# A change to a kernel

A Trainium2 kernel in raw Bass. Each change is traced through the code before it is run; then its result is given, and at the end why.

## The inputs

From the reference program:

~~~python
D_MODEL = 1024
BATCH = 1
SEQ = 512
DEPTH = 1
N_ATTN_HEADS = 8
ATTN_HEAD_DIM = 64
ATTN_WIDTH = N_ATTN_HEADS * ATTN_HEAD_DIM
N_REC_HEADS = 4
REC_HEAD_DIM = 128
REC_WIDTH = N_REC_HEADS * REC_HEAD_DIM
D_MIX = ATTN_WIDTH + REC_WIDTH
IN_COLS = 3 * ATTN_WIDTH + N_ATTN_HEADS + 4 * REC_WIDTH
SPLIT_POINTS = (ATTN_WIDTH, 2 * ATTN_WIDTH, 3 * ATTN_WIDTH,
                3 * ATTN_WIDTH + N_ATTN_HEADS,
                3 * ATTN_WIDTH + N_ATTN_HEADS + REC_WIDTH,
                3 * ATTN_WIDTH + N_ATTN_HEADS + 2 * REC_WIDTH,
                3 * ATTN_WIDTH + N_ATTN_HEADS + 3 * REC_WIDTH)
D_FF = 2816
CONV_WIDTH = 3
FOX_BLOCK = 128
HGRN_CHUNK = 64
LN_EPS = 1e-5
RMS_EPS = 1e-6
DEEPNORM_ALPHA = (2.0 * DEPTH) ** 0.25
DEEPNORM_BETA = (8.0 * DEPTH) ** -0.25
GRID_W = 64
CTX_LEN = 256
HEAD_DIM = 64
NA_HEADS = 8
NA_WIDTH = NA_HEADS * HEAD_DIM
NA_WIN_H = 8
NA_WIN_W = 16
HY_WIDTH = D_MODEL // 2
HY_ORDER = 2
HY_SHORT = 3
HY_EMB = 33
HY_FFN = 64
def setup_inputs(seed=0):
    out = dict(first_inputs(seed))
    for name, value in second_inputs(seed + 1).items():
        if name != "x":
            out[name + "_2"] = value
    return out
def setup_inputs(seed=0):
    import zlib
    import numpy as np
    out = dict(_drawn_inputs(seed))
    spreads = {}
    factors = {'fox_f_bias': 2.877,
     'fox_norm_g': 2.912,
     'hgrn_norm_g': 5.23,
     'conv_b': 8.0,
     'norm1_g_2': 6.816,
     'norm2_g_2': 32.992,
     'na_rpb_2': 64.0,
     'hy_conv_b_2': 3.938,
     'hy_sin_freq_2': 3.057,
     'final_g_2': 7.89}
    for name, (base, spread) in spreads.items():
        noise = np.random.default_rng([zlib.crc32(name.encode()), seed]).standard_normal(out[name].shape)
        drawn = base * np.exp(spread * noise) if base else spread * noise
        out[name] = __import__('jax').numpy.asarray(drawn.astype(out[name].dtype))
    for name, factor in factors.items():
        out[name] = (out[name] * factor).astype(out[name].dtype)
    return out
~~~

## The kernel

This version passes the check below. Parts that the changes do not touch are left out, as marked.

~~~python
from collections import deque
from contextlib import ExitStack
import numpy as np
import concourse.bass as bass
from concourse import mybir
F32 = mybir.dt.float32
F32R = mybir.dt.float32r
I32 = mybir.dt.int32
ALU = mybir.AluOpType
ACT = mybir.ActivationFunctionType
AX = mybir.AxisListType
P = 128
S = 512
D = 1024
# ... lines 15 to 20 left out
PCOLS = {}
# ... lines 22 to 27 left out
        PCOLS[name] = at
        at += n
    return at
NPC = _cols()
# ... lines 32 to 64 left out
        self.free = deque((t, list(free)) for t in tiles)
    def take(self):
        return self.free.popleft()
    def give(self, tile, *toks):
        self.free.append((tile, list(toks)))
def build(nc, ins, out, debug=None):
    ctx = ExitStack()
    with ctx:
        count = [0]
        def sb(name, shape, dt=F32, st=ctx):
            count[0] += 1
            return st.enter_context(nc.sbuf_tensor(f"{name}_{count[0]}", shape, dt))
        def sem(name):
            count[0] += 1
            return ctx.enter_context(nc.semaphore(f"{name}_{count[0]}"))
        def dram(name, shape):
            return nc.dram_tensor(name, shape, F32, kind="Internal").ap()
        PE, AC, VE, PO, SP = (Queue(sem(n)) for n in ("pe", "act", "dve", "pool", "sp"))
        def load(q, dst, src, *waits):
            s = sem("ld")
            return q.dma(lambda e: e.dma_start(dst, src), s, 16, *waits)
        stores = []
        def store(q, dst, src, *waits):
            t = load(q, dst, src, *waits)
            stores.append(t)
            return t
        def dump(name, ap, *toks):
            if debug and name in debug:
                store(PO, debug[name], ap, *toks)
        def bar():
            return [PE.last(), AC.last(), VE.last(), PO.last()]
        banks = Ring([ctx.enter_context(nc.psum_tensor(f"ps{i}", [P, 512], F32)) for i in range(8)])
        X = sb("X", [P, 4, D])
        NRAW, NHL = 3, 2
        raw = [sb("raw", [P, 2048]) for _ in range(NRAW)]
        whi = [sb("whi", [P, 2048], F32R) for _ in range(NHL)]
        wlo = [sb("wlo", [P, 2048], F32R) for _ in range(NHL)]
        pc = sb("pc", [P, NPC])
        ident = sb("ident", [P, P])
# ... lines 104 to 111 stand in the diff
            a = PCOLS[name] + i
            return pc[0:rows, a:a + 1]
        t_pc = load(SP, pc[:, :], ins["pc"])
        t_id = load(SP, ident[:, :], ins["ident"])
        t_tri = load(SP, tri[:, :], ins["tri"])
        t_ones = VE(lambda e: e.memset(onesf[:, :], 1.0))
        t_eps = [VE(lambda e: e.memset(eps[:, 0:1], 1e-5)), VE(lambda e: e.memset(eps[:, 1:2], 1e-6))]
        plan = []
        def plan_n(name, n, kind="w"):
            for i in range(n):
# ... lines 122 to 136 stand in the diff
        for j in range(2):
            plan.append(("w", ins["w_nao"][j]))
            plan.append(("w", ins["w_hyo"][j]))
        plan_n("w_out", 4)
        for j in range(11):
            plan.append(("w", ins["ffn_w1"][j]))
            plan.append(("w", ins["ffn_w3"][j]))
        plan_n("ffn_w2", 11)
        raw_sem = [sem(f"raw{i}") for i in range(NRAW)]
        raw_free = {i: [] for i in range(-NRAW, 0)}
        issued = [0]
        def pump():
            while issued[0] < len(plan) and issued[0] - NRAW in raw_free:
                i = issued[0]
                slot = i % NRAW
                src, dst = plan[i][1], raw[slot][:, :]
                SP.dma(lambda e, a=dst, b=src: e.dma_start(a, b), raw_sem[slot], 0, raw_free[i - NRAW])
                issued[0] += 1
        def raw_tok(i):
            return (raw_sem[i % NRAW], 16 * (i // NRAW + 1))
        conv_at = [i for i, p_ in enumerate(plan) if p_[0] == "w"]
        ada_at = deque(i for i, p_ in enumerate(plan) if p_[0] == "ada")
        converted = []
        w_done = {-2: [], -1: []}
        def convert():
            j = len(converted)
            i = conv_at[j]
            assert i < issued[0], (i, issued[0])
            r, h, l = raw[i % NRAW], whi[j % NHL], wlo[j % NHL]
            th = AC(lambda e: e.activation(h[:, :], r[:, :], ACT.Copy), raw_tok(i), w_done[j - NHL])
            tl = VE(lambda e: e.tensor_tensor(l[:, :], r[:, :], h[:, :].bitcast(F32), ALU.subtract),
                    raw_tok(i), th, w_done[j - NHL])
            converted.append((h, l, [th, tl]))
# ... lines 170 to 175 stand in the diff
                convert()
            if len(converted) == j + 1 and j + 1 < len(conv_at) and conv_at[j + 1] < issued[0]:
                convert()
            used[0] += 1
            return j, *converted[j]
        def weights_done(j, tok):
            w_done[j] = [tok]
        def ada_chunk():
            i = ada_at.popleft()
            assert i < issued[0]
            return i, raw[i % NRAW], raw_tok(i)
        def ada_done(i, *toks):
            raw_free[i] = list(toks)
            pump()
        pump()
        def split(src, hi, lo, *w):
            th = AC(lambda e: e.activation(hi, src, ACT.Copy), *w)
            tl = VE(lambda e: e.tensor_tensor(lo, src, hi.bitcast(F32), ALU.subtract), *w, th)
            return [th, tl]
# ... lines 195 to 198 left out
        def stats(x, n, *w):
# ... lines 200 to 202 left out
            for t in range(n):
                bs = small[:, 32 + 12 * t:44 + 12 * t]
                a = [VE(lambda e, t=t, c=c, bs=bs: e.bn_stats(bs[:, 6 * c:6 * c + 6], x[:, t, 512 * c:512 * c + 512]), *w)
                     for c in range(2)]
                toks.append(VE(lambda e, t=t, bs=bs: e.bn_aggr(mv[:, t, :], bs.rearrange("p (a b) -> p a b", a=2)), a))
            ts = AC(lambda e: e.activation(rs, mv[:, :, 1], ACT.Sqrt, bias=eps[:, 0:1]), toks, t_eps)
            tr = VE(lambda e: e.reciprocal(rs, rs), ts)
            return mv, rs, tr
        def layer_norm(x, *w):
            mv, rs, tr = stats(x, 4, *w)
            return [VE(lambda e, t=t: e.tensor_scalar(x[:, t, :], x[:, t, :], mv[:, t, 0:1], rs[:, t:t + 1],
                                                      ALU.subtract, ALU.mult), tr) for t in range(4)]
        def rms_rows(x, n, dst, *w):
# ... lines 216 to 219 left out
            tr = VE(lambda e: e.reciprocal(rs, rs), ts)
# ... lines 221 to 236 left out
        def tok_major(nk, rows, xt, ncol, evac, per=4):
            for cg in range(ncol):
                bs = [banks.take() for _ in rows]
                for kg in range(nk // per):
                    j, h, l, tw = weights()
                    for r, (xh, xl, t) in enumerate(rows):
                        b, free = bs[r]
                        def go(e, b=b, t=t, kg=kg, h=h, l=l, xh=xh, xl=xl):
                            for kk in range(per):
                                k = kg * per + kk
                                m = mm3(e, b[:, :], xh[:, k, P * t:P * t + P], xl[:, k, P * t:P * t + P],
                                        h[:, 512 * kk:512 * kk + 512], l[:, 512 * kk:512 * kk + 512],
                                        k == 0, k == nk - 1)
                            return m
# ... lines 251 to 254 left out
        def chan_tile(xh, xl, xt, h, l, tw, m, nk=8, width=256, n=S):
            b, free = banks.take()
            def go(e):
                for k in range(nk):
                    a = k * width + P * m
                    o = mm3(e, b[:, 0:n], h[:, a:a + P], l[:, a:a + P], xh[:, k, 0:n], xl[:, k, 0:n],
                            k == 0, k == nk - 1)
                return o
            return b, PE(go, xt, tw, free)
        def bcast_row(dst, name, i=0, *w):
            return load(PO, dst, bass.AP(ins[name].tensor, D * i, [[0, P], [1, dst.shape[-1]]]), *w)
# ... lines 266 to 268 left out
        def load_tables(st, *w):
            tabs, toks = [], []
            for i in range(2):
                j, h, l, tw = weights()
                th = sb("tabh", [P, 2048], F32R, st)
                tl = sb("tabl", [P, 2048], F32R, st)
# ... lines 275 to 280 left out
        def filters():
            st = ExitStack()
# ... lines 283 to 297 left out
            def sine(b, bias, dst, tp):
# ... lines 299 to 301 left out
                tb = t
# ... lines 303 to 311 left out
            th, tb = sine(b, pcol("hy_b1", 0, 64), hid[0], tp)
# ... lines 313 to 315 left out
            th, tb = sine(b, pcol("hy_b2", 0, 64), hid[1], tp)
# ... lines 317 to 323 left out
            for n in range(2):
                t_pm = []
                for t in range(4):
                    got = []
                    for dr in range(2):
                        b, free = banks.take()
                        col = (2 * dr + n) * 512
# ... lines 331 to 334 left out
                        tv = VE(lambda e, b=b, m=m, di=di: e.tensor_tensor(m[:, :], b[:, :], dec[:, di, :], ALU.mult),
                                tp, t_dec, mf)
                        banks.give(b, tv)
                        if dr == 0 and t == 0:
                            tv = VE(lambda e, m=m, n=n: e.tensor_tensor(m[0:1, :], m[0:1, :], hyb[:, 512 * n:512 * n + 512],
                                                                        ALU.add), tv, t_hyb)
                        got.append((m, tv))
                    (mf_, tf), (mb_, tb_) = got
                    both = []
                    for i, op in ((0, ALU.add), (1, ALU.subtract)):
                        s, sf = sd.take()
                        tq = PO(lambda e, s=s, op=op, a=mf_, c=mb_: e.tensor_tensor(s[:, :], a[:, :], c[:, :], op),
                                tf, tb_, sf)
                        both.append(tq)
                        sp = split(s[:, :], pm[2 * i][:, t, :], pm[2 * i + 1][:, t, :], tq, pm_free)
# ... lines 350 to 353 left out
                for f in range(4):
                    for (thh, tll), pi, slot in ((tc, 0, f), (ts_, 2, 4 + f)):
                        b, free = banks.take()
                        def go(e, b=b, thh=thh, tll=tll, pi=pi, f=f):
                            for t in range(4):
                                a = 512 * t + P * f
                                m = mm3(e, b[:, :], thh[:, a:a + P], tll[:, a:a + P], pm[pi][:, t, :], pm[pi + 1][:, t, :],
                                        t == 0, t == 3)
                            return m
                        tp = PE(go, t_tab, t_pm, free)
                        k, kf = ko.take()
                        tv = VE(lambda e, b=b, k=k: e.tensor_scalar(k[:, :], b[:, :], 2.0 / 1024, None, ALU.mult), tp, kf)
                        banks.give(b, tv)
                        t_kd[n][slot] = load(PO, kd[n, slot], k[:, :], tv)
                        ko.give(k, t_kd[n][slot])
                pm_free = [tp]
            st.close()
            return [t for r in t_kd for t in r]
        kd_all = filters()
        m1 = ExitStack()
# ... lines 374 to 379 stand in the diff
        tmpt = [sb("tmp", [P, 512], F32, xts) for _ in range(4)]
        b0 = bar() + kd_all
        t_bg = bcast_row(bcg[:, :], "rows", 0)
        t_bb = bcast_row(bcb[:, :], "rows", 1)
        t_ln = layer_norm(X, t_x)
        tmp = Ring(tmpt, *b0)
        t_xt, tpl = to_channels(X, 4, xh, xl, lambda k: pcol("ln_emb_g", k), lambda k: pcol("ln_emb_b", k), tmp, t_ln,
                                b0, t_pc)
        t_X = []
        for t in range(4):
            a = PO(lambda e, t=t: e.tensor_tensor(X[:, t, :], X[:, t, :], bcg[:, :], ALU.mult), tpl, t_bg)
            t_X.append(PO(lambda e, t=t: e.tensor_tensor(X[:, t, :], X[:, t, :], bcb[:, :], ALU.add), a, t_bb))
        dump("x1", X[:, :, :], t_X)
        def chan_group(evac, n=2):
            for c in range(n):
# ... lines 395 to 398 left out
                weights_done(j, PE.last())
        t_q = {}
        def act_to(dst, func, scale=1.0):
            def f(i, b, tp):
                t = AC(lambda e: e.activation(dst[:, i, :], b[:, :], func, scale=scale), tp, b0)
                t_q.setdefault(id(dst), []).append(t)
                return t
            return f
        def ve_to(dst):
            def f(i, b, tp):
                t = VE(lambda e: e.tensor_copy(dst[:, i, :], b[:, :]), tp, b0)
                t_q.setdefault(id(dst), []).append(t)
                return t
            return f
        chan_group(act_to(qr, ACT.Silu))
        tok_major(8, [(xh, xl, t) for t in range(4)], t_xt, 1, lambda t, cg, b, tp: banks.give(b, act_to(gr, ACT.Silu)(t, b, tp)))
        def log_sigmoid(b, rows, bias, dst, tp, kdst=None):
# ... lines 416 to 418 left out
            ta = AC(lambda e: e.activation(u, z, ACT.Abs), tz, uf)
            te = AC(lambda e: e.activation(u, u, ACT.Exp, scale=-1.0), ta)
            tl = AC(lambda e: e.activation(u, u, ACT.Ln, bias=1.0), te)
            td = VE(lambda e: e.scalar_tensor_tensor(out=dst, in0=z, scalar=0.0, in1=u, op0=ALU.min, op1=ALU.subtract),
                    tl, b0)
            tk = td
            if kdst is not None:
                t1 = VE(lambda e: e.tensor_scalar(z, z, -1.0, 0.0, ALU.mult, ALU.min), td)
                t2 = VE(lambda e: e.tensor_tensor(z, z, u, ALU.subtract), t1)
                tk = AC(lambda e: e.activation(kdst, z, ACT.Exp), t2, b0)
# ... lines 429 to 432 left out
        b, tp = chan_tile(xh, xl, t_xt, h, l, tw, 0)
# ... lines 434 to 436 left out
        tz, tf, _ = log_sigmoid(b, 8, pcol("fbias", 0, 8), lfa[:, :], tp)
        banks.give(b, tz)
        t8 = PO(lambda e: e.memset(ones5[:, :], 1.0), b0)
        tsc = VE(lambda e: e.tensor_tensor_scan(nca[:, :], ones5[0:8, :], lfa[:, :], 0.0, ALU.mult, ALU.add), tf, t8)
        t_nca = VE(lambda e: e.tensor_scalar(nca[:, :], nca[:, :], -1.0, None, ALU.mult), tsc)
        t_g, t_kr = [], []
        def gate(i, b, tp):
            tz, tf, tk = log_sigmoid(b, P, 0.0, gc[:, i, :], tp, kr[:, i, :])
            for c in range(4):
                a = slice(P * c, P * c + P)
                t_g.append(VE(lambda e, a=a: e.tensor_tensor_scan(gc[:, i, a], ones5[:, a], gc[:, i, a], 0.0,
                                                                  ALU.mult, ALU.add), tf, t8))
# ... lines 449 to 451 left out
        chan_group(act_to(qa, ACT.Copy, 0.125))
        chan_group(ve_to(ka))
        tok_major(8, [(xh, xl, t) for t in range(4)], t_xt, 1, lambda t, cg, b, tp: banks.give(b, ve_to(va)(t, b, tp)))
        tok_major(8, [(xh, xl, t) for t in range(4)], t_xt, 1, lambda t, cg, b, tp: banks.give(b, act_to(vr, ACT.Copy)(t, b, tp)))
        for n_, t_ in (("qr", qr), ("gr", gr), ("qa", qa), ("ka", ka), ("va", va), ("vr", vr)):
            dump(n_, t_[:, :, :], t_q[id(t_)])
# ... lines 458 to 463 stand in the diff
        dd = [sb("dd", [P, 1024], F32, hs) for _ in range(3)]
        xx = [sb("xx", [P, 1024], F32, hs) for _ in range(3)]
        sc = sb("sc", [P, 4, 512], F32, hs)
        b1 = bar()
        t_lvm = load(SP, lvm[:, :, :], ins["levels"], b1)
        gcf, krf, qrf = gc[:, :, :].rearrange("p a b -> p (a b)"), kr[:, :, :].rearrange("p a b -> p (a b)"), \
            qr[:, :, :].rearrange("p a b -> p (a b)")
        tq, tkr, tg = t_q[id(qr)], t_kr, t_g
        t_sc = []
        for hd in range(4):
            b, free = banks.take()
            def go(e, b=b, hd=hd):
                for c in range(4):
                    a = slice(P * c, P * c + P)
                    m = e.matmul(b[:, a], kr[:, hd, a], qr[:, hd, a], start=True, stop=True)
                return m
            tp = PE(go, tkr, tq, free)
            tv = VE(lambda e, b=b, hd=hd: e.tensor_tensor(
                sc[:, hd, :].rearrange("p (a b) -> p a b", a=4), b[:, :].rearrange("p (a b) -> p a b", a=4),
                ident[:, :].unsqueeze(1).broadcast_to([P, 4, P]), ALU.mult), tp, t_id, b1)
# ... lines 484 to 525 stand in the diff
        el = sb("el", [P, 16], F32, hs)
        gl = gcf.rearrange("p (n w) -> p n w", w=P)
        t_el = AC(lambda e: e.activation(el[:, :], gl[:, :, P - 1], ACT.Exp), tg, b1)
        t_qe, t_ke = [], []
        for hp in range(2):
            own = slice(1024 * hp, 1024 * hp + 1024)
            (d_, df), (x_, xf) = dring.take(), xring.take()
            te = AC(lambda e, d_=d_, own=own: e.activation(d_[:, :], gcf[:, own], ACT.Exp), tg, df)
            t1 = VE(lambda e, d_=d_, own=own: e.tensor_tensor(qrf[:, own], d_[:, :], qrf[:, own], ALU.mult),
                    te, tq, t_sc, PE.last())
            t_qe.append(t1)
            dring.give(d_, t1)
            g3 = gl[:, 8 * hp:8 * hp + 8, :]
            t1 = VE(lambda e, x_=x_, g3=g3: e.tensor_tensor(x_[:, :].rearrange("p (n w) -> p n w", w=P),
                                                            g3[:, :, P - 1:P].broadcast_to([P, 8, P]), g3, ALU.subtract),
                    tg, xf)
            te = AC(lambda e, x_=x_: e.activation(x_[:, :], x_[:, :], ACT.Exp), t1)
            t1 = VE(lambda e, x_=x_, own=own: e.tensor_tensor(krf[:, own], x_[:, :], krf[:, own], ALU.mult),
                    te, tkr, t_sc, PE.last(), PO.last())
            t_ke.append(t1)
            xring.give(x_, t1)
        qe, ke = qrf, krf
        t_kt = []
        for hd in range(4):
            b, free = banks.take()
            tp = PE(lambda e, b=b, hd=hd: [e.transpose(b[:, P * c:P * c + P], ke[:, 512 * hd + P * c:512 * hd + P * c + P],
                                                       ident[:, :]) for c in range(3)][-1], t_ke, free)
            tv = AC(lambda e, b=b, hd=hd: e.activation(kt[:, hd, :, :].rearrange("p a b -> p (a b)"), b[:, 0:384], ACT.Copy),
                    tp, b1)
            banks.give(b, tv)
            t_kt.append(tv)
# ... lines 557 to 560 left out
        for c in range(4):
            b, free = banks.take()
            def go(e, b=b, c=c):
                for hd in range(4):
                    a = slice(P * hd, P * hd + P)
                    m = e.matmul(b[:, a], sc[:, hd, P * c:P * c + P], vr[:, c, a], start=True, stop=(c == 0))
                    if c:
                        m = e.matmul(b[:, a], qe[:, 512 * hd + P * c:512 * hd + P * c + P], st8[:, hd, :],
                                     start=False, stop=True)
                return m
# ... lines 571 to 607 left out
        def attention(idx, scores, n, bias_ap, tbias, vblocks, tv_, hcol, dst, b_, done):
            mx, ng, sm, rc = (st4[:, idx, i:i + 1] for i in range(4))
            nb = n // P
            def one():
# ... lines 612 to 617 left out
                t2 = VE(lambda e: e.tensor_scalar(ng, mx, -1.0, None, ALU.mult), t1)
                t3 = AC(lambda e: e.activation(p_[:, 0:n], s_[:, 0:n], ACT.Exp, bias=ng, accum_out=sm), t2, pf, b_)
                sq.give(s_, t3)
                return p_, t3, t1
            def two(got):
                p_, t3, _ = got
# ... lines 624 to 632 left out
            def three(got):
                r_, t4, t6 = got
                bo, free = banks.take()
                def go(e):
                    for i in range(nb):
                        m = e.matmul(bo[:, 0:P], r_[:, P * i:P * i + P], vblocks[i], start=(i == 0), stop=(i == nb - 1))
                    return m
# ... lines 640 to 658 left out
        for hd in range(8):
            for t in range(4):
                def job(hd=hd, t=t):
                    ht, po, n = hd // 2, 64 * (hd % 2), P * (t + 1)
                    if t == 0:
                        n_, nf = ncb.take()
                        b, free = banks.take()
                        tp = PE(lambda e: e.matmul(b[:, :], sel[:, hd, :], nca[:, :], start=True, stop=True),
# ... lines 667 to 671 left out
                    def scores():
                        b, free = banks.take()
                        def go(e):
                            e.matmul(b[:, 0:n], qa[po:po + 64, ht, P * t:P * t + P], ka[po:po + 64, ht, 0:n],
                                     start=True, stop=False)
                            return e.matmul(b[:, P * t:n], ident[:, :], tri[:, :], start=False, stop=True)
                        return b, PE(go, tqa, tka, t_tri, free)
                    return attention(4 * hd + t, scores, n, n_[:, 0:n], tn,
                                     [va[:, i, P * ht:P * ht + P] for i in range(t + 1)], tva, po,
                                     oa[:, t, 64 * hd:64 * hd + 64], b2, t_oa)
                jobs.append(job)
# ... lines 683 to 688 stand in the diff
        ns = ExitStack()
        mh = sb("mh", [P, 8, S], F32R, ns)
        ml = sb("ml", [P, 8, S], F32R, ns)
        mt = Ring([sb("mt", [P, 512], F32, ns) for _ in range(2)])
        b3 = bar()
        msq = small[:, 112:160].rearrange("p (t h) -> p t h", t=4)
        toks = []
        for t in range(4):
            for o, q_, nh, m0 in ((oa, qa, 8, 0), (orr, ka, 4, 8)):
                ta = AC(lambda e, t=t, o=o, q_=q_: e.activation(q_[:, t, :], o[:, t, :], ACT.Square), t_oa, t_om, b3)
                toks.append(VE(lambda e, t=t, q_=q_, nh=nh, m0=m0: e.tensor_reduce(
                    msq[:, t, m0:m0 + nh], q_[:, t, :].rearrange("p (h d) -> p h d", h=nh), AX.X, ALU.add), ta))
        ta = AC(lambda e: e.activation(msq[:, :, 0:8], msq[:, :, 0:8], ACT.Sqrt, bias=eps[:, 1:2], scale=1.0 / 64), toks, t_eps)
        tb = AC(lambda e: e.activation(msq[:, :, 8:12], msq[:, :, 8:12], ACT.Sqrt, bias=eps[:, 1:2], scale=1.0 / P), toks, t_eps)
        tr = VE(lambda e: e.reciprocal(small[:, 112:160], small[:, 112:160]), ta, tb)
        t_m = []
        for t in range(4):
            for o, nh, dh, m0 in ((oa[:, t, :], 8, 64, 0), (orr[:, t, :], 4, P, 8)):
                tt = VE(lambda e, t=t, o=o, nh=nh, m0=m0, dh=dh: e.tensor_tensor(
                    o.rearrange("p (h d) -> p h d", h=nh), o.rearrange("p (h d) -> p h d", h=nh),
                    msq[:, t, m0:m0 + nh].unsqueeze(2).broadcast_to([P, nh, dh]), ALU.mult), tr)
                if m0:
                    tt = PO(lambda e, t=t, o=o: e.tensor_tensor(o, o, gr[:, t, :], ALU.mult), tt, tgr)
                t_m.append(tt)
        t_mt = []
        for k in range(8):
            b, free = banks.take()
            tp = PE(lambda e, b=b, k=k: [e.transpose(b[:, P * t:P * t + P], (oa if k < 4 else orr)[:, t, P * (k % 4):P * (k % 4) + P], ident[:, :])
# ... lines 717 to 724 left out
        def add_residual(t_in):
            got = [[None] * 2 for _ in range(4)]
            def f(t, cg, b, tp):
                tk = VE(lambda e: e.scalar_tensor_tensor(out=X[:, t, 512 * cg:512 * cg + 512],
                                                         in0=X[:, t, 512 * cg:512 * cg + 512], scalar=ALPHA, in1=b[:, :],
                                                         op0=ALU.mult, op1=ALU.add), tp, t_in)
                banks.give(b, tk)
                got[t][cg] = tk
            return f, got
        f, got = add_residual(t_X)
        tok_major(8, [(mh, ml, t) for t in range(4)], t_mt, 2, f)
# ... lines 736 to 808 stand in the diff
            parts = {}
            def part(k):
                (ah, al), af = ring.take()
                parts[k] = ah, al, split(act[:, k, :], ah[:, :], al[:, :], t_act[k], af)
            for k in range(3):
                part(k)
            for ch in range(NFF // 2):
                j, h, l, tw = weights()
                for kk in range(2):
                    k = 2 * ch + kk
                    ah, al, sp = parts[k]
                    def go(e, ah=ah, al=al, h=h, l=l, k=k, kk=kk, t=0):
                        for cg in range(2):
                            a = 1024 * kk + 512 * cg
                            m = mm3(e, bs[t][cg][0][:, :], ah[:, P * t:P * t + P], al[:, P * t:P * t + P],
                                    h[:, a:a + 512], l[:, a:a + 512], k == 0, k == NFF - 1)
                        return m
                    for t in range(4):
                        tp = PE(lambda e, go=go, t=t: go(e, t=t), sp, tw, [bs[t][c][1] for c in range(2)])
                        if k == NFF - 1:
                            for cg in range(2):
                                evac(t, cg, bs[t][cg][0], tp)
                    ring.give((ah, al), tp)
# ... lines 832 to 839 stand in the diff
        xh = sb("xh", [P, 8, S], F32R, f1)
# ... lines 841 to 848 stand in the diff
        for t in range(4):
# ... lines 850 to 856 stand in the diff
            t = AC(lambda e: e.activation(y[:, :], b[:, :], ACT.Identity, bias=pcol(name + "_b", c),
                                          scale=pcol(name + "_w", n * w0 + c)), tp, yf, t_pc)
            for w, sh in more:
                o, i = (slice(sh, S), slice(0, S - sh)) if sh > 0 else (slice(0, S + sh), slice(-sh, S))
                t = VE(lambda e, w=w, o=o, i=i: e.scalar_tensor_tensor(
                    out=y[:, o], in0=b[:, i], scalar=pcol(name + "_w", n * w + c), in1=y[:, o],
                    op0=ALU.mult, op1=ALU.add), t)
            return t
        for j2 in range(11):
            held = []
            for part in range(2):
                j, h, l, tw = weights()
                for m in range(2):
                    c = 2 * j2 + m
                    b, tp = chan_tile(xh, xl, t_xt, h, l, tw, m)
                    y, yf = yt.take()
                    t = conv3(b, c + NFF * part, "conv", 2 * NFF, ((2, 0), (1, 1), (0, 2)), tp, yf, y)
                    banks.give(b, t)
                    if part == 0:
                        t = AC(lambda e, y=y: e.activation(y[:, :], y[:, :], ACT.Gelu), t)
                        held.append((y, t))
                    else:
                        ya, ta = held[m]
                        t = PO(lambda e, c=c, y=y, ya=ya, act=act: e.tensor_tensor(act[:, c, :], ya[:, :], y[:, :], ALU.mult),
                               t, ta, b4)
                        t_act[c] = t
# ... lines 883 to 890 stand in the diff
        f, got = add_residual(t_X)
        down(act, t_act, f, f1, [])
        f1.close()
        f0.close()
        dump("mod", mod[:, :], t_mod)
        q2 = ExitStack()
# ... lines 897 to 908 left out
        xr = sb("xr", [P, 4, D], F32, f3)
        b5 = bar() + t_gate
        tmp = Ring(tiles, b5)
        cx = xr[:, 0:2, :]
        t_c = load(AC, cx, ins["ctx"].rearrange("(t p) d -> p t d", p=P), b5)
        t_cn = rms_rows(cx, 2, xr[:, 2:4, :], t_c, b5)
        t_ct, tpc = to_channels(xr[:, 2:4, :], 2, ch, cl, lambda k: mod[:, 56 + k:57 + k], lambda k: mod[:, 16 + k:17 + k],
                                tmp, t_cn, b5, t_mod)
        t_ln = layer_norm(X, got, b5)
        t_X = []
        for t in range(4):
            a = VE(lambda e, t=t: e.tensor_tensor(X[:, t, :], X[:, t, :], bcg[:, :], ALU.mult), t_ln, t_bg)
            t_X.append(VE(lambda e, t=t: e.tensor_tensor(X[:, t, :], X[:, t, :], bcb[:, :], ALU.add), a, t_bb))
        dump("x3", X[:, :, :], t_X)
        t_xr = rms_rows(X, 4, xr, t_X, tpc, t_cn)
        t_xt, tpl = to_channels(xr, 4, xh, xl, lambda k: mod[:, 48 + k:49 + k], lambda k: mod[:, k:k + 1], tmp, t_xr,
# ... lines 925 to 928 left out
        SWAP = list(range(16, 32)) + list(range(16))
# ... lines 930 to 934 left out
        def rotary(i, b, tp, scale, dst, view):
# ... lines 936 to 939 left out
            t2 = VE(lambda e: e.stream_shuffle(c[:, :], a[:, :], SWAP), t1, cf)
            t3 = VE(lambda e: e.tensor_tensor(c[:, :], c[:, :], rope[:, 1, :], ALU.mult), t2, t_rope)
# ... lines 942 to 1001 left out
        for n_, t_, k_ in (("qn", qn, t_q2), ("qt", qt, t_q2), ("kr2", kr2, t_k2), ("kc", kc, t_kc), ("vc", vc, t_vc)):
# ... lines 1003 to 1042 left out
        for hd in range(8):
# ... lines 1044 to 1051 left out
                        def go(e):
                            keys = kr2[po:po + 64, ht, :].rearrange("p (r c) -> p r c", c=64)[:, :, KC0[t]:KC0[t] + 32]
                            e.matmul(b[:, 0:256].rearrange("p (r c) -> p r c", c=32), qt[po:po + 64, ht, P * t:P * t + P],
                                     keys, start=True, stop=True)
                            return e.matmul(b[:, 256:512], qn[po:po + 64, ht, P * t:P * t + P], kc[po:po + 64, ht, :],
                                            start=True, stop=True)
# ... lines 1058 to 1088 left out
        tq = Ring([sb("tq", [P, 512], F32, hy) for _ in range(8)], b7)
        t_z, t_x1 = [], []
        for src in range(2):
# ... lines 1092 to 1116 left out
                    def go(e, b=b, th=th, tl=tl, f=f):
                        for t in range(4):
                            a = 512 * t + P * f
                            m = mm3(e, b[:, :], th[:, a:a + P], tl[:, a:a + P], zh[:, t, :], zl[:, t, :], t == 0, t == 3)
                        return m
# ... lines 1122 to 1145 left out
                    def go(e, b=b, t=t):
                        for f in range(4):
                            a = 512 * f + P * t
                            mm3(e, b[:, :], ch_[:, a:a + P], cl_[:, a:a + P], yy[0][:, f, :], yy[1][:, f, :], f == 0, False)
                            m = mm3(e, b[:, :], sh_[:, a:a + P], sl_[:, a:a + P], yy[2][:, f, :], yy[3][:, f, :],
                                    False, f == 3)
                        return m
# ... lines 1153 to 1165 left out
                    def go(e, b=b, k=k):
                        for f in range(4):
                            a = slice(512 * f, 512 * f + 512)
                            c = slice(P * k, P * k + P)
                            mm3(e, b[:, :], yy[0][:, f, c], yy[1][:, f, c], ch_[:, a], cl_[:, a], f == 0, False)
                            m = mm3(e, b[:, :], yy[2][:, f, c], yy[3][:, f, c], sh_[:, a], sl_[:, a], False, f == 3)
                        return m
# ... lines 1173 to 1192 left out
        t_bg = bcast_row(bcg[:, :], "rows", 6, t_X) if False else load(
            PO, bcg[:, :], bass.AP(gated.tensor, 0, [[0, P], [1, D]]), t_gate, t_X)
# ... lines 1195 to 1238 left out
        f, got = gated_residual(t_X, t_bg)
# ... lines 1240 to 1244 left out
        f1 = ExitStack()
# ... lines 1246 to 1250 left out
        t_bg = load(PO, bcg[:, :], bass.AP(gated.tensor, D, [[0, P], [1, D]]), t_gate, b8)
        t_bb = bcast_row(bcb[:, :], "rows", 6, b8)
# ... lines 1253 to 1256 left out
        for j2 in range(11):
# ... lines 1258 to 1310 left out
def _col(v, rows=None):
# ... lines 1312 to 1315 left out
def constants():
# ... lines 1317 to 1329 left out
    L = 512
    tl = np.linspace(0.0, 1.0, L).astype(np.float32).astype(f64)
# ... lines 1332 to 1340 left out
    lv = np.zeros((P, 7, P), np.int32)
# ... lines 1342 to 1358 left out
    for v, (tb, kc0) in enumerate(((0, 0), (1, 8), (3, 32))):
        cq = 16 * tb + 15 - np.arange(P) % 16
        st = np.clip(cq - 8, 0, 48)
# ... lines 1362 to 1382 left out
    ba = a["b_ada_2"][0].reshape(6, D)
# ... lines 1384 to 1407 left out
    arrays, ins = {}, {}
# ... lines 1409 to 1411 left out
        ins[name] = nc.dram_tensor(f"in_{name}", a.shape, mybir.dt.from_np(a.dtype), kind="ExternalInput").ap()
# ... lines 1413 to 1416 left out
~~~

## The check

Each version is built for the chip and then run in the instruction-level simulator with its race detector on. The run must end, and the outputs must be finite and agree with the reference within bounds. A version can fail by a data race, a semaphore race, a deadlock, NaN or inf, wrong values, a read of memory that it has not written, or a refusal by the build. The simulator fills memory that was never written with NaN and refuses most reads of bytes that still belong to an earlier tile.

## Change 1, to the kernel above

~~~diff
--- before.py
+++ after.py
@@ -104,8 +104,9 @@
         tri = sb("tri", [P, P])
         onesf = sb("onesf", [P, P])
         eps = sb("eps", [P, 2])
-        bcg = sb("bcg", [P, D])
-        bcb = sb("bcb", [P, D])
+        cs = sb("cs", [P, 16])
+        bc = sb("bc", [P, 2 * D])
+        bcg, bcb = bc[:, 0:D], bc[:, D:2 * D]
         mod = sb("mod", [P, 64])
         small = sb("small", [P, 256])
         def pcol(name, i=0, rows=P):
@@ -122,15 +123,9 @@
                 plan.append((kind, ins[name][i]))
         plan_n("dftf", 2)
         plan_n("w_in", 15)
+        plan_n("ada", 24, "ada")
         plan_n("w_o", 4)
-        ada = [("ada", ins["ada"][i]) for i in range(24)]
-        for j in range(11):
-            plan.append(("w", ins["w_up"][2 * j]))
-            plan.append(ada.pop(0))
-            plan.append(("w", ins["w_up"][2 * j + 1]))
-            plan.append(ada.pop(0))
-            if j < 2:
-                plan.append(ada.pop(0))
+        plan_n("w_up", 22)
         plan_n("w_down", 11)
         plan_n("w_in2", 20)
         plan_n("dfts", 2)
@@ -170,6 +165,10 @@
             raw_free[i] = [th, tl]
             pump()
         used = [0]
+        def ahead():
+            j = len(converted)
+            if j <= used[0] + 1 and j < len(conv_at) and conv_at[j] < issued[0] and j - NHL in w_done:
+                convert()
         def weights():
             j = used[0]
             if len(converted) == j:
@@ -374,6 +373,7 @@
         wide = [sb(n, [P, 4, 512], F32, m1) for n in ("qr", "kr", "gc", "vr", "gr", "qa", "ka", "va")]
         qr, kr, gc, vr, gr, qa, ka, va = wide
         nca = sb("nca", [8, S], F32, m1)
+        row = sb("row", [1, D], F32, m1)
         xts = ExitStack()
         xh = sb("xh", [P, 8, S], F32R, xts)
         xl = sb("xl", [P, 8, S], F32R, xts)
@@ -458,6 +458,77 @@
         dump("gc", gc[:, :, :], t_g)
         dump("kr", kr[:, :, :], t_kr)
         xts.close()
+        gated = dram("gated", [2, D])
+        t_mod, t_gate = [], []
+        t_cs = AC(lambda e: e.activation(cs[:, :], pc[:, PCOLS["c"]:PCOLS["c"] + 16], ACT.Silu), t_pc)
+        def adaln(st, w):
+            acc = bc
+            acc2 = sb("acc2", [P, 2048], F32, st)
+            ta, tb = [w, t_X], w
+            tl = load(PO, row[:, :], ins["b_ada_gates"][0:1, :], w)
+            for a in range(24):
+                g, k = divmod(a, 8)
+                i, r, tr = ada_chunk()
+                def step(dst, col, k=k, r=r):
+                    if k == 0:
+                        return lambda e: e.tensor_scalar(dst[:, :], r[:, :], col, None, ALU.mult)
+                    return lambda e: e.scalar_tensor_tensor(out=dst[:, :], in0=r[:, :], scalar=col, in1=dst[:, :],
+                                                            op0=ALU.mult, op1=ALU.add)
+                ta = VE(step(acc, cs[:, k:k + 1]), tr, t_cs, ta)
+                if g == 0:
+                    tb = VE(step(acc2, cs[:, 8 + k:9 + k]), tr, t_cs, tb)
+                ada_done(i, ta, tb)
+                yield
+                if k == 7:
+                    b, free = banks.take()
+                    def cols(e, b=b, g=g):
+                        for n, src in ((16, acc), (16, acc2)) if g == 0 else ((8, acc),):
+                            o = 16 if src is acc2 else 0
+                            c0 = 1024 if g == 1 else 0
+                            for i in range(n):
+                                m = e.matmul(b[:, o + i:o + i + 1], src[:, c0 + P * i:c0 + P * i + P], onesf[:, 0:1],
+                                             start=True, stop=True)
+                        return m
+                    tp = PE(cols, ta, tb, free, t_ones)
+                    ba = PCOLS["b_ada"]
+                    if g == 0:
+                        t1 = [VE(lambda e, b=b, o=o: e.tensor_tensor(mod[:, o:o + 16], b[:, o:o + 16], pc[:, ba:ba + 16],
+                                                                     ALU.add), tp, t_pc) for o in (0, 16)]
+                        banks.give(b, t1)
+                        n1 = PCOLS["norm1_g"]
+                        t2 = [VE(lambda e, o=o: e.scalar_tensor_tensor(
+                            out=mod[:, 48 + o // 2:56 + o // 2], in0=mod[:, o + 8:o + 16], scalar=1.0,
+                            in1=pc[:, n1:n1 + 8], op0=ALU.add, op1=ALU.mult), t1) for o in (0, 16)]
+                        t_mod.extend(t1 + t2)
+                    elif g == 1:
+                        t1 = VE(lambda e, b=b: e.tensor_tensor(mod[:, 32:40], b[:, 0:8], pc[:, ba + 24:ba + 32], ALU.add), tp)
+                        banks.give(b, t1)
+                        t_mod.append(t1)
+                    else:
+                        n2 = PCOLS["norm2_g"]
+                        t1 = VE(lambda e, b=b: e.tensor_tensor(mod[:, 40:48], b[:, 0:8], pc[:, ba + 32:ba + 40], ALU.add), tp)
+                        banks.give(b, t1)
+                        t_mod.append(VE(lambda e: e.scalar_tensor_tensor(
+                            out=mod[:, 40:48], in0=mod[:, 40:48], scalar=1.0, in1=pc[:, n2:n2 + 8],
+                            op0=ALU.add, op1=ALU.mult), t1))
+                    if g:
+                        t3 = []
+                        for h in range(2):
+                            b, free = banks.take()
+                            c0 = 512 * h + (1024 if g == 2 else 0)
+                            tp = PE(lambda e, b=b, c0=c0: e.matmul(b[0:1, :], onesf[:, 0:1], acc[:, c0:c0 + 512],
+                                                                   start=True, stop=True), ta, free)
+                            t3.append(VE(lambda e, b=b, h=h: e.tensor_tensor(row[0:1, 512 * h:512 * h + 512], b[0:1, :],
+                                                                             row[0:1, 512 * h:512 * h + 512], ALU.add),
+                                         tp, tl))
+                            banks.give(b, t3[-1])
+                        t_row = load(PO, gated[g - 1:g, :], row[:, :], t3)
+                        t_gate.append(t_row)
+                        if g == 1:
+                            tl = load(PO, row[:, :], ins["b_ada_gates"][1:2, :], t_row)
+                    ta = tb = tp
+            t_gate.append(tp)
+            yield
         oa, orr = kr, vr
         hs = ExitStack()
         lvm = sb("lvm", [P, 7, P], I32, hs)
@@ -484,42 +555,60 @@
             banks.give(b, tv)
             t_sc.append(tv)
         dring, xring = Ring(dd, b1), Ring(xx, b1)
+        ada_steps = adaln(hs, b1)
+        stages = []
         for lv in range(7):
             w = 1 << lv
             nb = 1024 // (2 * w)
             for hp in range(2):
                 def halves(ap, w=w):
                     return ap.rearrange("p (n s w) -> p n s w", s=2, w=w)
-                own = slice(1024 * hp, 1024 * hp + 1024)
-                g_, q_, k_ = halves(gcf[:, own]), halves(qrf[:, own]), halves(krf[:, own])
-                (dt_, df), (xt_, xf) = dring.take(), xring.take()
-                d_, x_ = halves(dt_[:, :]), halves(xt_[:, :])
-                anchor = g_[:, :, 0, w - 1:w].broadcast_to([P, nb, w])
-                ta = VE(lambda e, d_=d_, g_=g_, an=anchor: e.tensor_tensor(d_[:, :, 1, :], g_[:, :, 1, :], an, ALU.subtract),
-                        tg, df)
-                tb = PO(lambda e, d_=d_, g_=g_, an=anchor: e.tensor_tensor(d_[:, :, 0, :], an, g_[:, :, 0, :], ALU.subtract),
-                        tg, df)
-                te = AC(lambda e, d=dt_: e.activation(d[:, :], d[:, :], ACT.Exp), ta, tb)
-                t1 = VE(lambda e, d_=d_, x_=x_, q_=q_: e.tensor_tensor(x_[:, :, 1, :], d_[:, :, 1, :], q_[:, :, 1, :],
-                                                                       ALU.mult), te, xf, tq)
-                t2 = PO(lambda e, d_=d_, x_=x_, k_=k_: e.tensor_tensor(x_[:, :, 0, :], d_[:, :, 0, :], k_[:, :, 0, :],
-                                                                       ALU.mult), te, xf, tkr)
-                dring.give(dt_, t1, t2)
-                for hd in (2 * hp, 2 * hp + 1):
-                    b, free = banks.take()
-                    def go(e, b=b, hd=hd, x=xt_):
-                        for c in range(4):
-                            a = slice(512 * (hd % 2) + P * c, 512 * (hd % 2) + P * c + P)
-                            m = e.matmul(b[:, P * c:P * c + P], x[:, a], x[:, a], start=True, stop=True)
-                        return m
-                    tp = PE(go, t1, t2, free)
-                    tv = VE(lambda e, b=b, hd=hd, lv=lv: e.copy_predicated(
-                        sc[:, hd, :].rearrange("p (a b) -> p a b", a=4),
-                        lvm[:, lv, :].unsqueeze(1).broadcast_to([P, 4, P]),
-                        b[:, :].rearrange("p (a b) -> p a b", a=4)), tp, t_lvm, t_sc[hd])
-                    banks.give(b, tv)
-                    t_sc[hd] = tv
-                xring.give(xt_, tp)
+                def decay(hp=hp, halves=halves, w=w, nb=nb):
+                    g_ = halves(gcf[:, 1024 * hp:1024 * hp + 1024])
+                    dt_, df = dring.take()
+                    d_ = halves(dt_[:, :])
+                    anchor = g_[:, :, 0, w - 1:w].broadcast_to([P, nb, w])
+                    ta = VE(lambda e: e.tensor_tensor(d_[:, :, 1, :], g_[:, :, 1, :], anchor, ALU.subtract), tg, df)
+                    tb = PO(lambda e: e.tensor_tensor(d_[:, :, 0, :], anchor, g_[:, :, 0, :], ALU.subtract), tg, df)
+                    return dt_, AC(lambda e: e.activation(dt_[:, :], dt_[:, :], ACT.Exp), ta, tb)
+                def products(got, hp=hp, halves=halves):
+                    dt_, te = got
+                    own = slice(1024 * hp, 1024 * hp + 1024)
+                    q_, k_, d_ = halves(qrf[:, own]), halves(krf[:, own]), halves(dt_[:, :])
+                    xt_, xf = xring.take()
+                    x_ = halves(xt_[:, :])
+                    t1 = VE(lambda e: e.tensor_tensor(x_[:, :, 1, :], d_[:, :, 1, :], q_[:, :, 1, :], ALU.mult), te, xf, tq)
+                    t2 = PO(lambda e: e.tensor_tensor(x_[:, :, 0, :], d_[:, :, 0, :], k_[:, :, 0, :], ALU.mult), te, xf, tkr)
+                    dring.give(dt_, t1, t2)
+                    bs = []
+                    for i in range(2):
+                        b, free = banks.take()
+                        def go(e, b=b, i=i):
+                            for c in range(4):
+                                a = slice(512 * i + P * c, 512 * i + P * c + P)
+                                m = e.matmul(b[:, P * c:P * c + P], xt_[:, a], xt_[:, a], start=True, stop=True)
+                            return m
+                        bs.append((b, PE(go, t1, t2, free)))
+                    xring.give(xt_, bs[1][1])
+                    return bs
+                def select(bs, hp=hp, lv=lv):
+                    for i, (b, tp) in enumerate(bs):
+                        hd = 2 * hp + i
+                        t_sc[hd] = VE(lambda e, b=b, hd=hd: e.copy_predicated(
+                            sc[:, hd, :].rearrange("p (a b) -> p a b", a=4),
+                            lvm[:, lv, :].unsqueeze(1).broadcast_to([P, 4, P]),
+                            b[:, :].rearrange("p (a b) -> p a b", a=4)), tp, t_lvm, t_sc[hd])
+                        banks.give(b, t_sc[hd])
+                stages.append((decay, products, select))
+        got_d, got_p = {}, {}
+        for i in range(len(stages) + 2):
+            if i < len(stages):
+                got_d[i] = stages[i][0]()
+            if 0 <= i - 1 < len(stages):
+                got_p[i - 1] = stages[i - 1][1](got_d[i - 1])
+            if i >= 2:
+                stages[i - 2][2](got_p[i - 2])
+            next(ada_steps)
         dump("sc", sc[:, :, :], t_sc)
         kt = sb("kt", [P, 4, 3, P], F32, hs)
         st8 = sb("st8", [P, 4, P], F32, hs)
@@ -683,6 +772,7 @@
         def after(i, t1):
             if i % 4 == 3:
                 ncb.give(held_n[i // 4][0], t1)
+            next(ada_steps, None)
         pipeline(jobs, after)
         dump("oatt", oa[:, :, :], t_oa)
         fs.close()
@@ -736,73 +826,6 @@
         dump("xmix", X[:, :, :], got)
         ns.close()
         m1.close()
-        def adaln():
-            acc = sb("acc", [P, 2048], F32, f1)
-            acc2 = sb("acc2", [P, 2048], F32, f1)
-            cs = sb("cs", [P, 16], F32, f1)
-            row = sb("row", [1, D], F32, f1)
-            t_cs = AC(lambda e: e.activation(cs[:, :], pc[:, PCOLS["c"]:PCOLS["c"] + 16], ACT.Silu), t_pc, b4)
-            ta, tb, t_row = b4, b4, b4
-            for a in range(24):
-                g, k = divmod(a, 8)
-                i, r, tr = ada_chunk()
-                def step(dst, col, k=k, r=r):
-                    if k == 0:
-                        return lambda e: e.tensor_scalar(dst[:, :], r[:, :], col, None, ALU.mult)
-                    return lambda e: e.scalar_tensor_tensor(out=dst[:, :], in0=r[:, :], scalar=col, in1=dst[:, :],
-                                                            op0=ALU.mult, op1=ALU.add)
-                ta = VE(step(acc, cs[:, k:k + 1]), tr, t_cs, ta)
-                if g == 0:
-                    tb = VE(step(acc2, cs[:, 8 + k:9 + k]), tr, t_cs, tb)
-                ada_done(i, ta, tb)
-                if k == 7:
-                    b, free = banks.take()
-                    def cols(e, b=b, g=g):
-                        for n, src in ((16, acc), (16, acc2)) if g == 0 else ((8, acc),):
-                            o = 16 if src is acc2 else 0
-                            c0 = 1024 if g == 1 else 0
-                            for i in range(n):
-                                m = e.matmul(b[:, o + i:o + i + 1], src[:, c0 + P * i:c0 + P * i + P], onesf[:, 0:1],
-                                             start=True, stop=True)
-                        return m
-                    tp = PE(cols, ta, tb, free, t_ones)
-                    bc = PCOLS["b_ada"]
-                    if g == 0:
-                        t1 = [VE(lambda e, b=b, o=o: e.tensor_tensor(mod[:, o:o + 16], b[:, o:o + 16], pc[:, bc:bc + 16],
-                                                                     ALU.add), tp, t_pc) for o in (0, 16)]
-                        banks.give(b, t1)
-                        n1 = PCOLS["norm1_g"]
-                        t2 = [VE(lambda e, o=o: e.scalar_tensor_tensor(
-                            out=mod[:, 48 + o // 2:56 + o // 2], in0=mod[:, o + 8:o + 16], scalar=1.0,
-                            in1=pc[:, n1:n1 + 8], op0=ALU.add, op1=ALU.mult), t1) for o in (0, 16)]
-                        t_mod.extend(t1 + t2)
-                    elif g == 1:
-                        t1 = VE(lambda e, b=b: e.tensor_tensor(mod[:, 32:40], b[:, 0:8], pc[:, bc + 24:bc + 32], ALU.add), tp)
-                        banks.give(b, t1)
-                        t_mod.append(t1)
-                    else:
-                        n2 = PCOLS["norm2_g"]
-                        t1 = VE(lambda e, b=b: e.tensor_tensor(mod[:, 40:48], b[:, 0:8], pc[:, bc + 32:bc + 40], ALU.add), tp)
-                        banks.give(b, t1)
-                        t_mod.append(VE(lambda e: e.scalar_tensor_tensor(
-                            out=mod[:, 40:48], in0=mod[:, 40:48], scalar=1.0, in1=pc[:, n2:n2 + 8],
-                            op0=ALU.add, op1=ALU.mult), t1))
-                    if g:
-                        tl = load(PO, row[:, :], ins["b_ada_gates"][g - 1:g, :], t_row)
-                        t3 = []
-                        for h in range(2):
-                            b, free = banks.take()
-                            c0 = 512 * h + (1024 if g == 2 else 0)
-                            tp = PE(lambda e, b=b, c0=c0: e.matmul(b[0:1, :], onesf[:, 0:1], acc[:, c0:c0 + 512],
-                                                                   start=True, stop=True), ta, free)
-                            t3.append(VE(lambda e, b=b, h=h: e.tensor_tensor(row[0:1, 512 * h:512 * h + 512], b[0:1, :],
-                                                                             row[0:1, 512 * h:512 * h + 512], ALU.add),
-                                         tp, tl))
-                            banks.give(b, t3[-1])
-                        t_row = load(PO, gated[g - 1:g, :], row[:, :], t3)
-                        t_gate.append(t_row)
-                    ta = tb = tp
-                yield
         def down(act, t_act, evac, st, bw):
             ring = Ring([(sb("ah", [P, S], F32R, st), sb("al", [P, S], F32R, st)) for _ in range(3)], bw)
             bs = [[banks.take() for _ in range(2)] for _ in range(4)]
@@ -832,8 +855,6 @@
                     if k + 3 < NFF:
                         part(k + 3)
                 weights_done(j, tp)
-        gated = dram("gated", [2, D])
-        t_mod, t_gate = [], []
         f0 = ExitStack()
         act = sb("act", [P, NFF, S], F32, f0)
         f1 = ExitStack()
@@ -841,8 +862,8 @@
         xl = sb("xl", [P, 8, S], F32R, f1)
         b4 = bar()
         yt = Ring([sb("yt", [P, S], F32, f1) for _ in range(6)], b4)
-        t_bg = bcast_row(bcg[:, :], "rows", 2, t_X)
-        t_bb = bcast_row(bcb[:, :], "rows", 3, t_X)
+        t_bg = bcast_row(bcg[:, :], "rows", 2, t_X, t_gate)
+        t_bb = bcast_row(bcb[:, :], "rows", 3, t_X, t_gate)
         t_ln = layer_norm(X, got)
         t_xt, tpl = to_channels(X, 4, xh, xl, lambda k: pcol("ln_mix_g", k), lambda k: pcol("ln_mix_b", k), yt, t_ln, b4)
         t_X = []
@@ -850,7 +871,6 @@
             a = PO(lambda e, t=t: e.tensor_tensor(X[:, t, :], X[:, t, :], bcg[:, :], ALU.mult), tpl, t_bg)
             t_X.append(PO(lambda e, t=t: e.tensor_tensor(X[:, t, :], X[:, t, :], bcb[:, :], ALU.add), a, t_bb))
         dump("x2", X[:, :, :], t_X)
-        ada_steps = adaln()
         t_act = [None] * NFF
         def conv3(b, c, name, n, taps, tp, yf, y):
             (w0, _), *more = taps
@@ -883,8 +903,6 @@
                         yt.give(ya, t)
                         yt.give(y, t)
                 weights_done(j, PE.last())
-                for _ in range(2 if part and j2 < 2 else 1):
-                    next(ada_steps)
         dump("act", act[:, :, :], t_act)
         t_bg = bcast_row(bcg[:, :], "rows", 4, t_X)
         t_bb = bcast_row(bcb[:, :], "rows", 5, t_X)
~~~

### Trace

1. Hunks in order.
 - Lines 104-111: `bcg`, `bcb` become halves of `bc` [P, 2048]; `cs` [P, 16] becomes persistent.
 - Plan: 24 ada chunks move between `w_in` and `w_o`; `w_up` becomes 22 contiguous entries.
 - `ahead()` is added.
 - `row` [1, D] is added to `m1`, after `nca`.
 - `adaln` moves up, with `acc = bc` and `acc2` in `hs`.
 - The level loop becomes three stages: decay, products, select.
 - `after` steps the generator.
 - The old `adaln`, its declarations and its `next` calls are removed.
 - The loads of rows 2 and 3 gain `t_gate`.

2. Plan indices: `dftf` 0-1, `w_in` 2-16, ada 17-40, `w_o` 41-44. After entry 16 is converted, `issued` is 20, so chunks 17, 18 and 19 are in flight. The first `ada_chunk` takes 17 and passes `i < issued[0]`. Chunk 20 reuses slot 2 and waits for `raw_free[17] = [ta, tb]`, which covers both VE readers. After chunk 40, `issued` is 44, so `w_o` entry 41 is available to `weights()`. No printed line calls `ahead()`.

3. Generator count: the stage loop runs 14 + 2 = 16 trips with one `next` each, consuming chunks 0-15. Attention makes 32 calls to `after`: 8 further chunks, then a 25th resumption that runs the last `k == 7` block and appends `tp`. `next(ada_steps, None)` absorbs the rest. `t_gate` and `t_mod` are complete before `m1.close()`.

4. Does `acc2` outlive `hs`? It is written at chunks 0-7 and read by `cols` on the ninth `next`, trip i = 8 of 16. Every use is emitted inside the level loop, while `hs` is open. No later group names `acc2`. Closed.

5. `bc` as accumulator: the earlier readers of `bcg` and `bcb` are PO ops ending in `t_X`. The first `ta` waits `[w, t_X]`, and `t_X` is read at the first `next`, when it still means the x1 list. The rows 2 and 3 DMAs overwrite `bc`; they wait `t_gate`, whose last entry is the final PE `tp`. The Trainium skill's TensorE page says matmuls complete in program order, so `tp` covers `cols` too. Group 1's `k == 0` overwrite waits `ta = tp` of group 0. Closed.

6. Stages: at trip i, decay takes a third `dring` tile at most, while products(i-1) returns one with `t1, t2`. PSUM holds two banks from stage i-2 and two from i-1, plus one for `adaln`, out of eight. `xring.give(xt_, bs[1][1])` carries the second PE token, which follows the first. `select` waits `tp` and the previous `t_sc[hd]`. The later `krf` overwrite waits `PO.last()`, and `qrf` is read only by VE and PE. The printed lambdas use per-call locals or defaults. Closed.

7. Deadlock: each new wait names a token created earlier in emission order. The PO store of `row` waits `t3`, from VE ops waiting PE ops waiting `ta`, all emitted before. The raw waits name issued DMAs. No cycle is visible.

8. Space at the level and transpose phase, bytes per partition. Persistent: 16384 + 24576 + 32768 + 1536 + 8 + 64 + 8192 + 256 + 1024 = 84808, plus `pc`. `m1`: 65536 + 2048 + 4096 = 71680. `hs`: lvm 3584 + dd 12288 + xx 12288 + sc 8192 + acc2 8192 + el 64 + kt 6144 + st8 2048 = 52800. The sum is 209288, against about 208 KiB (224 KiB less 16 KiB), leaving about 3500 for `pc` and anything allocated in left-out lines. `NPC` is not printed; the visible names suggest some 350 columns, near 1400 bytes. The printed lines fit, narrowly, with a residual risk.

9. Operands: `bcg[:, :]` slices an access pattern again and `dst.shape[-1]` stays D. `acc[:, c0:c0 + 512]` reaches 2048 for g = 2, h = 1, inside `bc`. The DVE steps read SBUF with a [P, 1] scalar, and GpSimd touches no PSUM. `cs` is written by `t_cs` before the steps that wait on it. `mod` is written before any reader waits on `t_mod`. Legal.

10. `row` within the generator: it is loaded after `b1`, added to by VE after `tp, tl`, stored by DMA after `t3`, and reloaded for g = 2 after `t_row`. The last user is `t_row = load(PO, gated[g - 1:g, :], row[:, :], t3)` with g = 2, a DMA that reads `row`. Who waits for its completion before those bytes are reused? In the old code `row` was in `f1`, and after `f1.close()` the next region used `b5 = bar() + t_gate`. Now `row` is in `m1`, closed before `f0` and `f1` open.

11. Addresses, taking allocation as the nested scopes suggest. In `m1`, the wide tiles cover 0-65536, `nca` 65536-67584 and `row` 67584-71680. After `m1.close()`, `act` takes 22 * 2048 = 45056, `xh` 45056-61440, `xl` 61440-77824, and the six `yt` tiles reach 90112. So `row` lies under `xl`, k = 3 and k = 4, partition 0 included.

12. Waits before those `xl` writes: `to_channels(X, 4, xh, xl, ..., yt, t_ln, b4)`, with `b4 = bar()` and `t_ln = layer_norm(X, got)`. `bar` returns `[PE.last(), AC.last(), VE.last(), PO.last()]`. Does `PO.last()` include completion of a DMA issued from that queue? The `Queue` body is left out, but `load` gives each DMA its own semaphore, and `b0 = bar() + kd_all` and `b5 = bar() + t_gate` add DMA tokens separately. The Trainium skill's DMA page states that only the full semaphore count means the data has landed.

13. Could `t_gate` reach the `xl` writers indirectly? It is waited on by the `t_bg` and `t_bb` loads, which sit on PO. PO then runs the `X` scaling, after `tpl`. The layer norm ops are VE and AC. `split` uses AC for the high part and VE for the low part, and the evacuation from PSUM cannot be GpSimd. The body of `to_channels` is left out; its call passes neither `t_bg` nor `t_gate`. The g = 1 store is covered, since the reload waits for it and `t3` waits for `tl`. The g = 2 store has no such successor among the printed compute ops. The `mt`, `mh` and `tok_major` work between waits on nothing from it either.

14. Forecast. The pipelining, the `bc` reuse and the `acc2` lifetime close. What stays open is the final `row` store to `gated[1]`, a DMA read, against the VE writes in `f1` over the same bytes, ordered only by `b4`, which holds engine tokens. In time the store is probably long finished, so values would be right, but nothing orders the two and the race detector should report it. The tight space of step 8 ranks second. A data race is the likely first failure.

Verdict before the run: it fails with a data race (chance of passing: 24 in 100).

### Result

The version failed with a data race.

~~~text
RaceCondition: Single-core race (core 0)
WRITE(xl_137) without proper synchronization with prior op READ(row_88) that updates ld_130 to 16, but this WRITE only waited on ld_130 >= 0. The prior op is SDMA packets on SWDGE queue 0 (qPoolDynamic) engines 0,1,2,3,4,5,6,7,8,9,10,11,12,13,14,15 (#21 on engine 0).
Prior Instruction I-12735 :  PL DMACopy wait:S[dve_3]>=303 out=[dt.float32@gated_set+1024:[[64, 16], [1, 1], [1, 64]]] in=[dt.float32@row_88_set:[[1024, 1], [64, 16], [1, 64]]] queue=qPoolDynamic mode=Copy oob_is_err=True cce_op=AluOpType.bypass single_packet=False ant_dge_precooked=False  update:S[ld_130]+=16
Current Instruction I-10953 : DVE TensorTensor wait:S[act_2]>=221 out=[dt.float32r@xl_137_set+1536:[[4096, 128], [1, 512]]] in=[dt.float32@yt_141_set:[[512, 128], [1, 512]], dt.float32@xh_136_set+1536:[[4096, 128], [1, 512]]] op=AluOpType.subtract  update:S[dve_3]++1
~~~

## Trying a fix

Steps 10 to 14 found it: `row_88` is read by the `gated[1]` store (`gated_set+1024`), whose completion is `ld_130` reaching 16. The DVE write of `xl_137` at +1536, k = 3, waited for `ld_130` >= 0 only, because `b4 = bar()` leaves out `t_gate`.

~~~diff
--- before.py
+++ after.py
@@ -861,5 +861,5 @@
         xh = sb("xh", [P, 8, S], F32R, f1)
         xl = sb("xl", [P, 8, S], F32R, f1)
-        b4 = bar()
+        b4 = bar() + t_gate
         yt = Ring([sb("yt", [P, S], F32, f1) for _ in range(6)], b4)
         t_bg = bcast_row(bcg[:, :], "rows", 2, t_X, t_gate)
~~~

`t_gate` is complete after attention and holds both store tokens. `b4` seeds all six `yt` tiles and goes to `to_channels`, so the evacuation into `yt`, and the split that reads it into `xh` and `xl`, likely follow the store. The `act` products wait for `b4` too. `b5` already has this form. No space or new cycle is added, since the store depends only on earlier work. A later fault hidden by this one is the main remaining risk. Chance of passing: 86 in 100.

The patched version passed the check.

The run confirms the cause and the patch; the patched version was not run on a chip. It cures the fault and keeps the whole change. It orders slightly more than the fault needs: `yt` and `xh` writes also wait for the store, though only `xl` lies over `row`. That the order reaches `xl` through `yt` rests on left-out bodies, as the forecast's "likely" allows. The printed code shows no second place to mend.

## Why change 1 failed

The Trainium skill's DMA page gives the rule: only the full semaphore count shows that a DMA has finished. Before the change `row` stood in `f1`, where `b5 = bar() + t_gate` covered the next reuse of its bytes. A chip could be harmed too, since nothing orders the store before the write, and a late store would send `xl` bytes to `gated`; this was not tried on a chip.

The trace in hindsight. The trace's forecast was right, and steps 10 to 13 decided it.

Step 4's "No later group names `acc2`" is too strong: `o = 16 if src is acc2 else 0` runs in every group, but it only compares the object and reads none of its bytes. Step 6 counts one too many twice, which leaves its conclusion standing. "decay takes a third `dring` tile at most" is one too many: only tiles i-1 and i are out at once, so two. PSUM "plus one for `adaln`" is one too many as well: `select` returns its two banks before `next(ada_steps)`, so the peak is four.

Steps 12 and 13 rested on the left-out `Queue` and `to_channels` bodies; the run confirmed that the DVE write lacked the DMA wait. The patched version, with the same allocations, settles the space doubt of step 8.

To carry over. When a buffer moves to another allocation scope, find every DMA that still reads or writes it, and check that the next tenant's writes to those bytes are ordered after each such DMA's full completion count, by the barrier or by another chain of waits. The compute engines' last tokens do not give that order by themselves; they do where one of the operations they cover, or one ordered before them, waited for the DMA.
